# A change to a kernel

A Trainium2 kernel in Tile. Each change is traced through the code before it is run; then its result is given, and at the end why.

## The inputs

From the reference program:

~~~python
D_MODEL = 1024
BATCH = 1
SEQ = 1024
DEPTH = 1
CTX_LEN = 256
GRID_W = 64
HEAD_DIM = 64
GQA_HEADS = 8
GQA_KV_HEADS = 2
GQA_GROUP = GQA_HEADS // GQA_KV_HEADS
DIFF_HEADS = 4
DIFF_V_DIM = 2 * HEAD_DIM
MIX_WIDTH = GQA_HEADS * HEAD_DIM + DIFF_HEADS * DIFF_V_DIM
A_Q_COLS = GQA_HEADS * HEAD_DIM
A_KV_COLS = GQA_KV_HEADS * HEAD_DIM
B_QK_COLS = DIFF_HEADS * 2 * HEAD_DIM
B_V_COLS = DIFF_HEADS * DIFF_V_DIM
QKV_COLS = A_Q_COLS + 2 * A_KV_COLS + 2 * B_QK_COLS + B_V_COLS
Q_BLOCK = 128
ROPE_THETA = 10000.0
N_EXPERTS = 32
TOP_K = 4
D_FF = D_MODEL
SWIGLU_ALPHA = 1.702
SWIGLU_LIMIT = 7.0
EXPERT_BLOCK = 128
N_MOD = 6
EPS = 1e-6
kernel_name = 'hybrid_gqa_diffattn_moe_dit_layer'
_drawn_inputs = setup_inputs
def setup_inputs(seed: int = 0) -> dict:
    key = jax.random.key(seed)
    ks = jax.random.split(key, 21)
    f32 = jnp.float32
    nrm = lambda k, shape, s: jax.random.normal(k, shape, f32) * s
    return {
        'x': nrm(ks[0], (BATCH, SEQ, D_MODEL), 1.0),
        'c': nrm(ks[1], (BATCH, D_MODEL), 1.0),
        'ctx': nrm(ks[2], (BATCH, CTX_LEN, D_MODEL), 1.0),
        'c_ctx': nrm(ks[3], (D_MODEL,), 1.0),
        'w_ada': nrm(ks[4], (DEPTH, D_MODEL, N_MOD * D_MODEL), 0.5 * D_MODEL ** -0.5),
        'b_ada': nrm(ks[5], (DEPTH, N_MOD * D_MODEL), 0.02),
        'g_attn': 1.0 + nrm(ks[6], (DEPTH, D_MODEL), 0.05),
        'w_qkv': nrm(ks[7], (DEPTH, D_MODEL, QKV_COLS), D_MODEL ** -0.5),
        'gqa_q_norm': 1.0 + nrm(ks[8], (DEPTH, HEAD_DIM), 0.05),
        'gqa_k_norm': 1.0 + nrm(ks[9], (DEPTH, HEAD_DIM), 0.05),
        'diff_lambda': nrm(ks[10], (DEPTH, 4, HEAD_DIM), 0.1),
        'diff_subln': 1.0 + nrm(ks[11], (DEPTH, DIFF_V_DIM), 0.05),
        'w_o': nrm(ks[12], (DEPTH, MIX_WIDTH, D_MODEL), MIX_WIDTH ** -0.5),
        'g_ffn': 1.0 + nrm(ks[13], (DEPTH, D_MODEL), 0.05),
        'w_router': nrm(ks[14], (DEPTH, D_MODEL, N_EXPERTS), D_MODEL ** -0.5),
        'b_router': nrm(ks[15], (DEPTH, N_EXPERTS), 0.01),
        'w_in': nrm(ks[16], (DEPTH, N_EXPERTS, D_MODEL, 2 * D_FF), D_MODEL ** -0.5),
        'b_in': nrm(ks[17], (DEPTH, N_EXPERTS, 2 * D_FF), 0.02),
        'w_out': nrm(ks[18], (DEPTH, N_EXPERTS, D_FF, D_MODEL), D_FF ** -0.5),
        'b_out': nrm(ks[19], (DEPTH, N_EXPERTS, D_MODEL), 0.02),
        'g_final': 1.0 + nrm(ks[20], (D_MODEL,), 0.05),
    }
def setup_inputs(seed=0):
    import zlib
    import numpy as np
    out = dict(_drawn_inputs(seed))
    spreads = {}
    factors = {'g_attn': 5.981,
     'gqa_q_norm': 8.0,
     'gqa_k_norm': 8.0,
     'diff_lambda': 3.655,
     'diff_subln': 3.831,
     'b_router': 21.079,
     'b_in': 23.407,
     'b_out': 29.661,
     'g_ffn': 3.292}
    for name, (base, spread) in spreads.items():
        noise = np.random.default_rng([zlib.crc32(name.encode()), seed]).standard_normal(out[name].shape)
        drawn = base * np.exp(spread * noise) if base else spread * noise
        out[name] = __import__('jax').numpy.asarray(drawn.astype(out[name].dtype))
    for name, factor in factors.items():
        out[name] = (out[name] * factor).astype(out[name].dtype)
    return out
~~~

## The kernel

This version passes the check below. Parts that the changes do not touch are left out, as marked.

~~~python
import math
from contextlib import ExitStack
import concourse.bass as bass
import concourse.tile as tile
from concourse import mybir
from concourse.bass import ds
from concourse._compat import with_exitstack
F32 = mybir.dt.float32
F32R = mybir.dt.float32r
BF = mybir.dt.bfloat16
I32 = mybir.dt.int32
U32 = mybir.dt.uint32
# ... lines 13 to 17 left out
D = 1024
# ... lines 19 to 35 left out
class K:
# ... lines 37 to 61 left out
    def split(self, hi, lo, src):
        self.nc.scalar.activation(hi, src, AF.Copy)
# ... lines 64 to 89 left out
    def stage_a(self):
        nc, I, tc = self.nc, self.I, self.tc
        with ExitStack() as ctx:
# ... lines 93 to 127 left out
            def to_cols(t):
                with self.ahead('cols'):
# ... lines 130 to 132 left out
                    if t % 3:
                        nc.scalar.activation(xT[t], pt, AF.Copy)
# ... lines 135 to 149 left out
            def ada_steps(b):
# ... lines 151 to 155 left out
                def step(k):
# ... lines 157 to 163 left out
                    if k == 6:
                        ba.append(bias_rows(b))
# ... lines 166 to 178 left out
            def wload(ci, ks):
                with self.ahead(('w', ci)):
                    kind, c0, n, _ = chunks[ci]
                    res = []
                    for k in ks:
# ... lines 184 to 187 left out
                        nc.scalar.activation(wh[:, :n], w[:, :n], AF.Copy)
                        (nc.gpsimd if ci == 4 else nc.vector).tensor_tensor(
                            wl[:, :n], w[:, :n], wh[:, :n].bitcast(F32), op=OP.subtract)
                        res.append((wh[:, :n], wl[:, :n]))
# ... lines 192 to 231 left out
            for i, n in enumerate(("q", "k")):
                gc = sp.tile([128, 8, 64], F32, name=f"gc{n}")
                gs = sp.tile([128, 8, 64], F32, name=f"gs{n}")
                nc.gpsimd.tensor_mul(gc, tabs["rope_c"], gb[:, i:i + 1, :].to_broadcast([128, 8, 64]))
# ... lines 236 to 238 left out
                for a in range(2):
                    for h in range(2):
                        nc.gpsimd.tensor_mul(gv[:, :, a, h, :], tv[:, :, a, h, :],
                                             sw[:, a, 1 - h, None, :].rearrange("p o f -> p o f").to_broadcast([128, 8, 16]))
                gt[n] = (gc, gs)
            gt["b"] = (tabs["rope_c"], tabs["rope_s"])
            def rope(dst, src, t, which, nh):
# ... lines 246 to 250 left out
                nc.vector.tensor_mul(o3, x3, c[:, t:t + 1, :].to_broadcast([128, nh, 64]))
# ... lines 252 to 254 left out
                for b in range(2):
                    nc.vector.tensor_mul(t5[:, :, :, b, :], x5[:, :, :, 1 - b, :],
                                         s4[:, None, :, b, :].to_broadcast([128, nh, 2, 16]))
# ... lines 258 to 271 left out
            def finish(kind, t, p):
                with self.ahead(('fin', kind)):
# ... lines 274 to 281 left out
                    elif kind == "kava":
# ... lines 283 to 286 left out
                        else:
                            nc.vector.tensor_mul(k3, p[:, :128].rearrange("p (h d) -> p h d", d=64),
                                                 gb[:, 1:2, :].to_broadcast([128, 2, 64]))
                        nc.vector.tensor_mul(k3, k3, y[:, :, None].to_broadcast([128, 2, 64]))
                        nc.scalar.activation(o[:, 128:256], p[:, 128:256], AF.Copy)
# ... lines 292 to 295 left out
                        later.append((step + 3, prep))
                    elif kind == "vb":
                        nc.scalar.activation(o, p, AF.Copy)
                        store(self.vbd[r0:r0 + 128, :], o)
                    elif kind == "qb":
                        rope(o, p, t, "b", 8)
                        store(self.qd[t * 128:t * 128 + 128, 512:], o)
                    elif kind == "qa":
# ... lines 304 to 306 left out
                        nc.vector.tensor_mul(o3, o3, y[:, :, None].to_broadcast([128, 8, 64]))
                        if t == 0:
# ... lines 309 to 311 left out
                            later.append((step + 3, prep))
# ... lines 313 to 338 left out
            for b in (1, 2):
                for h in range(2):
                    for k in range(8):
                        extra.append(lambda b=b, h=h, k=k: ada_sum(b, h, k))
# ... lines 343 to 347 left out
            for ci, (kind, _, _, tiles) in enumerate(chunks):
                nxt = []
                for i, t in enumerate(tiles):
# ... lines 351 to 363 left out
                    if kind in ("qb", "vb"):
                        for _ in range(2):
                            if extra:
                                extra.pop(0)()
                                if len(extra) % 8 == 0:
                                    n = 3 - len(extra) // 8
                                    later.append((step + 1, lambda n=n: ada_row(1 + n // 2, n % 2)))
# ... lines 371 to 383 left out
    def hilo(self, dst, src):
        s3 = src.rearrange("p (h d) -> p h d", d=64)
        self.nc.scalar.activation(dst[:, :, 0, :].bitcast(F32R), s3, AF.Copy)
# ... lines 387 to 396 left out
    def qprep(self, qs, bank, Q, src):
        nc = self.nc
        self.hilo(qs, src)
        for g in range(2):
# ... lines 401 to 403 left out
            nc.scalar.activation(Q[0:64, 0, 4 * g:4 * g + 4, :], p[0:64, :4], AF.Copy)
# ... lines 405 to 407 left out
    def stage_c(self):
        nc, I, tc = self.nc, self.I, self.tc
        with ExitStack() as ctx:
# ... lines 411 to 499 left out
            for u in range(U + 2):
# ... lines 501 to 522 left out
                with self.ahead(('tpv', u < 32)):
                    for g in range(5):
                        w = tw[4 * g:4 * g + 4]
                        if w:
# ... lines 527 to 529 left out
                            nc.scalar.activation(PT[u - 1][:, 4 * g:4 * g + len(w), :], p[:, :len(w)], AF.Copy)
# ... lines 531 to 538 left out
                with self.ahead(('post', u < 34)):
                    if 0 <= u - 2 < 32:
                        nc.vector.tensor_copy(self.mixT[:, i2, t2 * 128:t2 * 128 + 128], pv)
                    elif u - 2 >= 32:
                        ot, sso = OT[t2]
                        nc.scalar.activation(ot[:, i2, :], pv, AF.Copy)
# ... lines 545 to 587 left out
    def norm(self, ot, sso, ml):
# ... lines 589 to 597 left out
        nc.gpsimd.tensor_tensor(ot, ot, self.sg[:, None, :].to_broadcast([128, 4, 128]), op=OP.mult)
    def to_mix(self, p, o, t):
        for h in range(4):
            self.nc.tensor.transpose(p[:, h, :], o[:, h, :], self.ident)
        self.nc.scalar.activation(self.mixT[:, 4:8, t * 128:t * 128 + 128], p[:, :4], AF.Copy)
# ... lines 603 to 605 left out
    def stage_d(self):
        nc, I, tc = self.nc, self.I, self.tc
        with ExitStack() as ctx:
# ... lines 609 to 612 left out
            for j in range(2):
                self.wo.append(self.rt.tile([128, 2, D], F32, name="woc", tag="rout", bufs=2))
# ... lines 615 to 626 left out
            for k in range(8):
# ... lines 628 to 630 left out
                wo.append((wh, wl))
# ... lines 632 to 669 left out
            def shift_logits():
# ... lines 671 to 676 left out
                for k in range(8):
                    nc.tensor.matmul(p[:, 32:64], bc[:, k:k + 1].to_broadcast([128, 128]), wr[:, k, :],
                                     start=k == 0, stop=k == 7)
                nc.vector.tensor_add(cb, p[:, 32:64], br)
            def part_a(t):
# ... lines 682 to 698 left out
                for c in parts:
                    nc.vector.tensor_mul(x1[:, c], pf[:, c], gt1[:, c])
                    nc.vector.tensor_add(x1[:, c], x1[:, c], xr[:, c])
                    sums.append(sp.tile([128, 1], F32, name="s2", tag="s2", bufs=4))
# ... lines 703 to 719 left out
            def main_lists(M4, pos, rec):
# ... lines 721 to 727 left out
                nc.vector.tensor_tensor(V, M4[:, :, None, :].to_broadcast([128, 4, 2, 32]),
                                        val[:, :, :, None].to_broadcast([128, 4, 2, 32]), op=OP.mult)
# ... lines 730 to 744 left out
                late.append(group)
# ... lines 746 to 748 left out
            def part_b(t):
# ... lines 750 to 754 left out
                nc.scalar.activation(ht, pt, AF.Copy)
# ... lines 756 to 778 left out
                nc.vector.tensor_copy(rec[:, :, 0], tok[:, t:t + 1].to_broadcast([128, 4]))
                M4 = sp.tile([128, 4, 32], F32, name="M4", tag="M4", bufs=2)
                nc.vector.tensor_tensor(M4, io4, ixf[:, :, None].to_broadcast([128, 4, 32]), op=OP.is_equal)
# ... lines 782 to 788 left out
                nc.vector.tensor_mul(Mp, M4, pr[:, None, :32].to_broadcast([128, 4, 32]))
# ... lines 790 to 796 left out
                for k in range(4):
# ... lines 798 to 804 left out
                    scat.append(i)
            for t in range(NT):
# ... lines 807 to 809 left out
                if t == NT - 1:
                    early.append(early_lists())
                    for k in range(2, 2 + 4):
                        w = self.ri.tile([128, 2048], F32, name="rin", tag="rin", bufs=8)
                        nc.sync.dma_start(w, rows(I["w_in"], k * 128 * 2048, 128, 2048))
                        self.first.append(w)
# ... lines 816 to 823 left out
                if t == 5:
                    self.first = []
                    for k in range(2):
                        w = self.rt.tile([128, 2 * D], F32, name="rin0", tag="rout", bufs=2)
                        nc.sync.dma_start(w, rows(I["w_in"], k * 128 * 2048, 128, 2048))
                        self.first.append(w)
# ... lines 830 to 858 left out
    def biases(self, sp):
# ... lines 860 to 866 left out
        for c in range(2):
# ... lines 868 to 876 left out
            b = self.bias[:, 768 * c:768 * c + 768]
            nc.scalar.activation(b, raw, AF.Copy)
            for h in (1, 3):
                q = slice(32 * h, 32 * h + 32)
                nc.vector.tensor_sub(b[q, :], raw[q, :], b[q, :].bitcast(F32))
        for h in range(4):
            q = slice(32 * h, 32 * h + 32)
            nc.vector.tensor_copy(self.selm[q, h // 2, :], self.ident[q, q])
    def stage_e(self):
        nc, I, tc = self.nc, self.I, self.tc
        ep = self.ep
        win, wout = I["w_in"], I["w_out"]
        NE = 32
        with ExitStack() as ctx:
            sp = self.pool("e1", ctx=ctx)
            ps = self.pool("eps", space=PSUM, ctx=ctx)
            ctx.enter_context(tc.manual_schedule())
            RAW_IN, RAW_OUT, XG, XT, ACT, H, L, Y, HL = {}, {}, {}, {}, {}, {}, {}, {}, {}
            VAL = {}
            nrin = [len(self.first) - 2]
            NW = 5
            def rin():
                nrin[0] += 1
                if nrin[0] % 9 >= 8:
                    return sp.tile([128, 2048], F32, name="rin", tag="rinx", bufs=1)
                return self.ri.tile([128, 2048], F32, name="rin", tag="rin", bufs=8)
            def load_in(e, ks=range(8), eng=nc.sync):
                RAW_IN.setdefault(e, list(self.first) if e == 0 else [])
                for k in ks:
                    w = rin()
                    eng.dma_start(w, rows(win, (e * 1024 + k * 128) * 2048, 128, 2048))
                    RAW_IN[e].append(w)
            def load_out(e, cs=range(4), eng=nc.sync):
                R = RAW_OUT.setdefault(e, [None] * 4)
                for c in cs:
                    if e == NE - 1:
                        w = rin()
                    else:
                        w = (self.rt if c < 2 else sp).tile([128, 2048], F32, name="rout", tag="rout", bufs=2)
                    eng.dma_start(w.rearrange("p (k n) -> p k n", k=2),
                                  bass.AP(tensor=wout.tensor, offset=wout.offset + (e * 1024 + c * 256) * 1024,
                                          ap=[[1024, 128], [128 * 1024, 2], [1, 1024]]))
                    R[c] = w
            def gather(e):
                gather_main(e)
                gather_left(e)
            def gather_main(e):
                xg = self.xg0 if e == 0 else sp.tile([128, D], F32, name="xg", tag="xg", bufs=1)
                if e > 0:
                    nc.gpsimd.indirect_dma_start(
                        out=xg, out_offset=None, in_=self.h2d[:, :],
                        in_offset=bass.IndirectOffsetOnAxis(ap=self.im[:, e:e + 1], axis=0))
                XG[e] = [xg]
            def gather_left(e):
                xl = sp.tile([128, 2, 256], F32, name="xgl", tag="xgl", bufs=1)
                for u in range(2):
                    nc.gpsimd.indirect_dma_start(
                        out=xl[:, u, :], out_offset=None, in_=self.h2d.rearrange("t (j d) -> (t j) d", j=4),
                        in_offset=bass.IndirectOffsetOnAxis(ap=self.il[:, u, e:e + 1], axis=0))
                XG[e].append(xl)
            def left_lists():
                LL = sp.tile([32, 64, 2], F32, name="LL", tag="xc", bufs=1)
                nc.sync.dma_start(LL, self.lst.rearrange("(e s) c -> e s c", e=32)[:, 128:192, :])
                jc = sp.tile([128, 1], F32, name="jc")
                for j in range(4):
                    nc.vector.memset(jc[32 * j:32 * j + 32, :], float(j))
                cp = sp.tile([32, 4, 128], F32, name="cp", tag="lnl", bufs=1)
                for u in range(2):
                    for c in range(2):
                        nc.vector.tensor_copy(cp[:, 2 * u + c, :].rearrange("p (j s) -> p j s", j=4),
                                              LL[:, None, 32 * u:32 + 32 * u, c].to_broadcast([32, 4, 32]))
                return cp, jc
            def left_lists2(cp, jc):
                p = ring()[:, :128].rearrange("p (k e) -> p k e", k=4)
                for k in range(4):
                    nc.tensor.transpose(p[:, k, :], cp[:, k, :], self.ident[:32, :32])
                for u in range(2):
                    nc.vector.tensor_scalar(self.il[:, u, :], p[:, 2 * u, :], 4.0, jc, op0=OP.mult, op1=OP.add)
                    nc.vector.tensor_copy(self.gl[:, u, :], p[:, 2 * u + 1, :])
            def sel(e, q, n=128):
# ... lines 957 to 966 stand in the diff
                if g == 0:
                    x = self.ap.tile([128, 16, 128], F32R, name="xt", tag="Q0" if e else "kSa")
                    XT[e] = x[:, 0:8], x[:, 8:16], sp.tile([128, 4, 128], F32, name="xc", tag="xc", bufs=1)
                xh, xlo, xc = XT[e]
                p = ring()
                for i in range(4):
                    src = xg[:, 512 * g + 128 * i:512 * g + 128 * i + 128] if g < 2 else \
                        xl[:, i // 2, 128 * (i % 2):128 * (i % 2) + 128]
                    nc.tensor.transpose(p[:, 128 * i:128 * i + 128], src, self.ident)
                p3 = p.rearrange("p (k q) -> p k q", k=4)
                if g < 2:
                    nc.scalar.activation(xh[:, 4 * g:4 * g + 4], p3, AF.Copy)
                    nc.vector.tensor_sub(xlo[:, 4 * g:4 * g + 4], p3, xh[:, 4 * g:4 * g + 4].bitcast(F32))
                else:
                    nc.scalar.activation(xc, p3, AF.Copy)
                    XG.pop(e)
            def split_w(src):
                h = sp.tile([128, 1024], F32R, name="wh", tag="wh", bufs=NW)
                l = sp.tile([128, 1024], F32R, name="wl", tag="wl", bufs=NW)
                nc.scalar.activation(h, src, AF.Copy)
                nc.vector.tensor_tensor(l, src, h.bitcast(F32), op=OP.subtract)
                return h, l
            def in_split(e, i):
                k, h = divmod(i, 2)
                HL["in", e, i] = split_w(RAW_IN[e][k][:, 1024 * h:1024 * h + 1024])
            def out_split(e, k):
                HL["out", e, k] = split_w(RAW_OUT[e][k // 2][:, 1024 * (k % 2):1024 * (k % 2) + 1024])
            def in_mm(e, i):
                k, h = divmod(i, 2)
                if i == 0:
                    H[e] = ps.tile([128, 2048], F32, name="H", tag="H", bufs=1)
                for b in (2 * i, 2 * i + 1) if i < 2 else ():
                    c = 512 * b if b < 3 else 0
                    nc.tensor.matmul(H[e][:, 512 * b:512 * b + 512], sel(e, b // 3), self.bias[:, c:c + 512],
                                     start=True, stop=False)
                wh, wl = HL.pop(("in", e, i))
                xh, xlo, _ = XT[e]
                for b in range(2):
                    c = slice(512 * b, 512 * b + 512)
                    self.mm3(H[e][:, 1024 * h + 512 * b:1024 * h + 512 * b + 512], xh[:, k, :], xlo[:, k, :],
                             wh[:, c], wl[:, c], False, k == 7)
# ... lines 1008 to 1018 stand in the diff
                        o = ls[u][32 * f:32 * f + 32, :]
                        for g in range(2):
                            c = 1024 * g + 256 * f
                            q, c = divmod(c, 1536)
                            nc.tensor.matmul(o[:, 256 * g:256 * g + 256], sel(e, q, 32).bitcast(F32),
                                             self.bias[:, c:c + 256].bitcast(F32), start=g == 0, stop=False,
                                             tile_position=(0, 32 * f))
                    for k in range(8):
                        j, h = divmod(k, 2)
                        for f in range(4):
                            w = RAW_IN[e][k].rearrange("p (g c) -> p g c", g=2)[:, :, 256 * f:256 * f + 256]
                            nc.tensor.matmul(ls[u][32 * f:32 * f + 32, :],
                                             xc[:, 2 * u + h, 32 * j:32 * j + 32], w,
# ... lines 1032 to 1038 stand in the diff
                nc.vector.tensor_scalar(gm, H[e][:, :1024], 7.0, None, op0=OP.min)
                nc.scalar.activation(gm, gm, AF.Gelu_apprx_sigmoid)
                nc.vector.tensor_scalar(ln, H[e][:, 1024:], 7.0, -7.0, op0=OP.min, op1=OP.max)
                A[e] = [gm, ln]
            def act_l(e):
                gm = sp.tile([128, 2, 256], F32, name="gal", tag="gal", bufs=1)
                ln = sp.tile([128, 2, 256], F32, name="lnl", tag="lnl", bufs=1)
                for u in range(2):
                    nc.vector.tensor_scalar(gm[:, u], L[e][u][:, :256], 7.0, None, op0=OP.min)
                    nc.vector.tensor_scalar(ln[:, u], L[e][u][:, 256:], 7.0, -7.0, op0=OP.min, op1=OP.max)
                nc.scalar.activation(gm, gm, AF.Gelu_apprx_sigmoid)
                AL[e] = [gm, ln]
            def act_b(e):
                gm, ln, gl, ll = A[e] + AL[e]
                nc.vector.scalar_tensor_tensor(gm, ln, 1.0, gm, op0=OP.add, op1=OP.mult)
                nc.vector.scalar_tensor_tensor(gl.rearrange("p u c -> p (u c)"), ll.rearrange("p u c -> p (u c)"), 1.0,
                                               gl.rearrange("p u c -> p (u c)"), op0=OP.add, op1=OP.mult)
            def act_cols(e, g):
                gm, gl = A[e][0], AL[e][0]
                if g == 0:
                    x = self.ap.tile([128, 16, 128], F32R, name="at", tag="kSa" if e < NE - 1 else "Q0")
                    ACT[e] = (x[:, 0:8], x[:, 8:16],
                              sp.tile([128, 4, 128], F32, name="ac", tag="ac", bufs=1))
                ah, al, ac = ACT[e]
                p = ring()
                for i in range(4):
                    src = gm[:, 512 * g + 128 * i:512 * g + 128 * i + 128] if g < 2 else \
                        gl[:, i // 2, 128 * (i % 2):128 * (i % 2) + 128]
                    nc.tensor.transpose(p[:, 128 * i:128 * i + 128], src, self.ident)
                p3 = p.rearrange("p (k q) -> p k q", k=4)
                if g < 2:
                    nc.scalar.activation(ah[:, 4 * g:4 * g + 4], p3, AF.Copy)
                    nc.vector.tensor_sub(al[:, 4 * g:4 * g + 4], p3, ah[:, 4 * g:4 * g + 4].bitcast(F32))
                else:
                    nc.scalar.activation(ac, p3, AF.Copy)
                    A.pop(e)
            def out_mm(e, k):
                if k == 0:
                    Y[e] = [ps.tile([128, 512], F32, name="y", tag="y", bufs=2) for _ in range(2)]
                    for b in range(2):
                        nc.tensor.matmul(Y[e][b], sel(e, 1), self.bias[:, 512 + 512 * b:1024 + 512 * b],
                                         start=True, stop=False)
                wh, wl = HL.pop(("out", e, k))
                ah, al, _ = ACT[e]
                for b in range(2):
                    c = slice(512 * b, 512 * b + 512)
# ... lines 1085 to 1091 stand in the diff
                                         sel(e, 1, 32).bitcast(F32),
                                         self.bias[:, 512 + 256 * j:768 + 256 * j].bitcast(F32),
                                         start=True, stop=False, tile_position=(0, 32 * j))
                    for k in range(8):
                        jj, h = divmod(k, 2)
                        for j in range(4):
                            nc.tensor.matmul(p[32 * j:32 * j + 32, 256 * u:256 * u + 256],
                                             ac[:, 2 * u + h, 32 * jj:32 * jj + 32],
                                             RAW_OUT[e][k // 2][:, 1024 * (k % 2) + 256 * j:1024 * (k % 2) + 256 * j + 256],
                                             start=False, stop=k == 7, tile_position=(0, 32 * j))
                beyond(e, unit)
            def result(e):
                y0, y1, yl = Y.pop(e)
                o = sp.tile([128, D], F32, name="o", tag="o", bufs=1)
                for b, y in enumerate((y0, y1)):
                    c = slice(512 * b, 512 * b + 512)
                    nc.vector.scalar_tensor_tensor(o[:, c], y, self.gm[:, e:e + 1], self.gt2[:, c],
                                                   op0=OP.mult, op1=OP.mult)
                ol = sp.tile([128, 2, 256], F32, name="ol", tag="ol", bufs=1)
                for u in range(2):
                    nc.vector.scalar_tensor_tensor(ol[:, u], yl[:, 256 * u:256 * u + 256], self.gl[:, u, e:e + 1],
                                                   self.gt2l, op0=OP.mult, op1=OP.mult)
                sc = [nc.gpsimd.indirect_dma_start(
                    out=self.acc[:, :], out_offset=bass.IndirectOffsetOnAxis(ap=self.im[:, e:e + 1], axis=0),
                    in_=o, in_offset=None, compute_op=OP.add)]
                for u in range(2):
                    nc.gpsimd.memset(spacer, 0.0)
                    i = nc.gpsimd.indirect_dma_start(
                        out=self.acc.rearrange("t (j d) -> (t j) d", j=4),
                        out_offset=bass.IndirectOffsetOnAxis(ap=self.il[:, u, e:e + 1], axis=0),
                        in_=ol[:, u, :], in_offset=None, compute_op=OP.add)
                    for x in sc:
# ... lines 1124 to 1131 stand in the diff
            load_in(1, range(2), nc.gpsimd)
            seq = []
            for e in range(NE + 1):
                if e < NE:
                    seq += [("in", e, i) for i in range(16)]
                if e > 0:
                    seq += [("out", e - 1, k) for k in range(8)]
            done = [0, 0]
            def split_ahead(used=0):
                done[1] += used
                while done[0] < min(len(seq), done[1] + NW):
                    kind, e, i = seq[done[0]]
                    if e not in (RAW_IN if kind == "in" else RAW_OUT):
                        break
                    (in_split if kind == "in" else out_split)(e, i)
                    done[0] += 1
            columns(0, 0)
            split_ahead()
            columns(0, 1)
            for e in range(NE + 1):
                if 0 < e < NE - 1:
                    gather(e + 1)
                for i in range(16 if e < NE else 0):
                    in_mm(e, i)
                    if e > 0 or i < 13:
                        split_ahead(1)
                    else:
                        done[1] += 1
                    if i == RI and e > 1:
                        result(e - 2)
                    if i in ACI and e > 0:
                        act_cols(e - 1, ACI.index(i))
                    if i == 0 and e == 0:
                        LLS = left_lists()
                    if i == 2 and e == 0:
                        left_lists2(*LLS)
                        gather_left(0)
                        load_out(0, range(2, 4), nc.gpsimd)
                    if i in (9, 10) and e == 0:
                        columns(1, i - 9)
# ... lines 1172 to 1184 stand in the diff
                    load_out(e)
                if e == 0:
                    load_out(0, range(2))
# ... lines 1188 to 1195 stand in the diff
                    if e < NE:
                        if k in COLS and e + 1 < NE:
                            columns(e + 1, COLS.index(k))
                        if k == (KAB if e < NE - 1 else 3):
# ... lines 1200 to 1207 stand in the diff
                    left_out(e - 1)
                    if e < NE:
                        if e < NE - 1:
                            load_out(e)
                        split_ahead()
            result(NE - 1)
    def overflow(self):
        nc, I, tc = self.nc, self.I, self.tc
        with ExitStack() as ctx:
            sp = self.pool("o1", ctx=ctx)
            ps = self.pool("ops", space=PSUM, ctx=ctx)
            one = sp.tile([1, 128], F32, name="one1")
            nc.vector.memset(one, 1.0)
            n = nc.values_load(self.on[0:1, 0:1], min_val=0, max_val=32)
            with tc.For_i(0, n, 1) as i:
                ev = nc.values_load(self.oe[0:1, ds(i, 1)], min_val=0, max_val=31, engines=[mybir.EngineType.SP])
                rv = nc.values_load(self.orow[0:1, ds(i, 1)], min_val=0, max_val=32 * SLOTS - 128,
                                    engines=[mybir.EngineType.SP])
                ll = sp.tile([128, 2], F32, name="oll")
                nc.sync.dma_start(ll, self.lst[ds(rv, 128), :])
                b = sp.tile([1, 3072], F32, name="ob")
                nc.sync.dma_start(b[:, :2048], I["b_in"][0, ds(ev, 1), :])
                nc.sync.dma_start(b[:, 2048:], I["b_out"][0, ds(ev, 1), :])
                ix = sp.tile([128, 1], I32, name="oix")
                nc.vector.tensor_copy(ix, ll[:, 0:1])
                xg = sp.tile([128, D], F32, name="oxg")
                nc.gpsimd.indirect_dma_start(out=xg, out_offset=None, in_=self.h2d[:, :],
                                             in_offset=bass.IndirectOffsetOnAxis(ap=ix[:, 0:1], axis=0))
                def cols(src):
                    c = sp.tile([128, 8, 128], F32, name="oc", tag="oc", bufs=2)
                    for g in range(2):
                        p = ps.tile([128, 4, 128], F32, name="oT", tag="oT", bufs=2)
                        for k in range(4):
                            s = 128 * (4 * g + k)
                            nc.tensor.transpose(p[:, k, :], src[:, s:s + 128], self.ident)
                        nc.scalar.activation(c[:, 4 * g:4 * g + 4, :], p, AF.Copy)
                    return c
                xc = cols(xg)
                H = ps.tile([128, 2048], F32, name="oH")
                for j in range(4):
                    nc.tensor.matmul(H[:, 512 * j:512 * j + 512], one, b[:, 512 * j:512 * j + 512], start=True, stop=False)
                for k in range(8):
                    w = sp.tile([128, 2048], F32, name="ow", tag="ow", bufs=4)
                    nc.sync.dma_start(w, I["w_in"][0, ds(ev, 1), 128 * k:128 * k + 128, :].rearrange("o p n -> (o p) n"))
                    for j in range(4):
                        nc.tensor.matmul(H[:, 512 * j:512 * j + 512], xc[:, k, :], w[:, 512 * j:512 * j + 512],
                                         start=False, stop=k == 7)
                gm = sp.tile([128, D], F32, name="ogm")
                sg = sp.tile([128, D], F32, name="osg")
                ln = sp.tile([128, D], F32, name="oln")
                nc.vector.tensor_scalar(gm, H[:, :1024], 7.0, None, op0=OP.min)
                nc.scalar.activation(sg, gm, AF.Sigmoid, scale=1.702)
                nc.vector.tensor_scalar(ln, H[:, 1024:], 7.0, -7.0, op0=OP.min, op1=OP.max)
                nc.vector.tensor_mul(sg, gm, sg)
                nc.vector.scalar_tensor_tensor(gm, ln, 1.0, sg, op0=OP.add, op1=OP.mult)
                ac = cols(gm)
                y = ps.tile([128, 1024], F32, name="oy")
                for j in range(2):
                    nc.tensor.matmul(y[:, 512 * j:512 * j + 512], one, b[:, 2048 + 512 * j:2560 + 512 * j],
                                     start=True, stop=False)
                for k in range(8):
                    w = sp.tile([128, 2048], F32, name="ow", tag="ow", bufs=4)
                    nc.sync.dma_start(w[:, :1024], I["w_out"][0, ds(ev, 1), 128 * k:128 * k + 128, :].rearrange("o p n -> (o p) n"))
                    for j in range(2):
                        nc.tensor.matmul(y[:, 512 * j:512 * j + 512], ac[:, k, :], w[:, 512 * j:512 * j + 512],
                                         start=False, stop=k == 7)
                o = sp.tile([128, D], F32, name="oo")
                nc.vector.scalar_tensor_tensor(o, y, ll[:, 1:2], self.gt2, op0=OP.mult, op1=OP.mult)
                nc.gpsimd.indirect_dma_start(out=self.acc[:, :],
                                             out_offset=bass.IndirectOffsetOnAxis(ap=ix[:, 0:1], axis=0),
                                             in_=o, in_offset=None, compute_op=OP.add)
    def final(self):
        nc, I = self.nc, self.I
        with ExitStack() as ctx:
            sp = self.pool("f1", ctx=ctx)
            gf = sp.tile([128, D], F32, name="gfin")
            nc.sync.dma_start(gf, bcast_row(I["g_final"], 0, D))
            out = self.out.rearrange("o t d -> (o t) d")
            y = []
            for t in range(NT):
                y.append(sp.tile([128, D], F32, name="y", tag="y", bufs=8))
# ... lines 1289 to 1299 left out
def layer(ctx, tc, I, out, dbg=None, stages="acdef"):
# ... lines 1301 to 1321 left out
    with ExitStack() as mctx:
# ... lines 1323 to 1326 left out
        with tc.using_default_side("right"):
            k.rt = k.pool("ring")
# ... lines 1329 to 1366 left out
~~~

## The check

Each version is built for the chip and then run in the instruction-level simulator with its race detector on. The run must end, and the outputs must be finite and agree with the reference within bounds. A version can fail by a data race, a semaphore race, a deadlock, NaN or inf, wrong values, a read of memory that it has not written, or a refusal by the build. The simulator fills memory that was never written with NaN and refuses most reads of bytes that still belong to an earlier tile. Tile gives a tile its slot at its first write; tiles of one tag take their slots in the order in which the code first writes them, while other ready work may be reordered; a deadlock over slots is found when the kernel is built.

## Change 1, to the kernel above

~~~diff
--- before.py
+++ after.py
@@ -957,10 +957,6 @@
                 return self.selm[:, q, e:e + 1].to_broadcast([128, n])
             def ring():
                 return ps.tile([128, 512], F32, name="r", tag="r", bufs=2)
-            def blank():
-                p = ring()
-                nc.scalar.activation(p, zero.to_broadcast([128, 512]), AF.Copy)
-                return p
             def columns(e, g):
                 xg = XG[e][0]
                 xl = XG[e][1] if g == 2 else None
@@ -1008,11 +1004,11 @@
             def beyond(e, unit):
                 with tc.If(VAL[e] > 128):
                     unit(0)
-                    with tc.If(VAL[e] > 160):
+                    with tc.If(VAL[e] > 160, preferred_fallthrough_block=False):
                         unit(1)
             def left_in(e):
                 xc = XT[e][2]
-                ls = L[e]
+                ls = L[e] = [ring(), ring()]
                 VAL[e] = nc.tensor.value_load(self.cnt[0:1, e:e + 1], min_val=0, max_val=1024)
                 def unit(u):
                     for f in range(4):
@@ -1032,7 +1028,7 @@
                                              start=False, stop=k == 7, tile_position=(0, 32 * f))
                 beyond(e, unit)
             A, AL = {}, {}
-            COLS, KB, ACI, RI, LB, KAB = (1, 3, 4), 5, (3, 5, 7), 1, 11, 6
+            COLS, ACI, RI, LI, KAB = (1, 3, 4), (3, 5, 7), 1, 13, 6
             def act_a(e):
                 gm = sp.tile([128, D], F32, name="ga", tag="ga", bufs=1)
                 ln = sp.tile([128, D], F32, name="ln", tag="ln", bufs=1)
@@ -1085,7 +1081,8 @@
                     self.mm3(Y[e][b], ah[:, k, :], al[:, k, :], wh[:, c], wl[:, c], False, k == 7)
             def left_out(e):
                 ac = ACT[e][2]
-                p = Y[e][2]
+                p = ring()
+                Y[e].append(p)
                 def unit(u):
                     for j in range(4):
                         nc.tensor.matmul(p[32 * j:32 * j + 32, 256 * u:256 * u + 256],
@@ -1124,8 +1121,6 @@
                         tc.declare_no_dep(i.ins, x.ins, reason="an expert's tokens are distinct, and so are the dummies")
                     sc.append(i)
             spacer = sp.tile([1, 1], F32, name="spacer")
-            zero = sp.tile([128, 1], F32, name="zero")
-            nc.vector.memset(zero, 0.0)
             gather_main(0)
             load_in(0, range(6, 8), nc.gpsimd)
             gather_main(1)
@@ -1172,13 +1167,16 @@
                     if i == 11 and e == 0:
                         columns(0, 2)
                         gather_left(1)
-                    if i == LB:
-                        L[e] = [blank(), blank()]
+                    if i == LI and e > 0:
+                        left_in(e)
+                    if i == LI + 1 and e > 0:
+                        act_l(e)
                 if e == NE:
                     result(e - 2)
                 if e < NE:
+                    if e == 0:
+                        left_in(0)
                     act_a(e)
-                    left_in(e)
                 if e + 1 < NE:
                     load_in(e + 1, range(8) if e else range(2, 8))
                 if e == NE - 1:
@@ -1188,8 +1186,6 @@
                     act_l(0)
                     split_ahead()
                     columns(1, 2)
-                elif e < NE:
-                    act_l(e)
                 for k in range(8 if e > 0 else 0):
                     out_mm(e - 1, k)
                     split_ahead(1)
@@ -1200,8 +1196,6 @@
                             act_b(e)
                         if e == NE - 1 and k in (5, 6, 7):
                             act_cols(e, (5, 6, 7).index(k))
-                    if k == KB:
-                        Y[e - 1].append(blank())
                 if e == 0:
                     act_b(e)
                 if e > 0:
~~~

### Trace

**Step 1. The hunks, in order.**
- Hunk 1: `blank()` is removed. It took a PSUM tile of tag `r` (128 × 512 fp32, one 2 KiB bank, `bufs=2`) and wrote zeros over all of it on ScalarE.
- Hunk 2a: the inner `tc.If(VAL[e] > 160)` gains `preferred_fallthrough_block=False`.
- Hunk 2b: `left_in` takes `L[e] = [ring(), ring()]` itself, two tiles of tag `r`.
- Hunk 3: `KB` and `LB` are dropped, `LI = 13` is added.
- Hunk 4: `left_out` takes `p = ring()` and appends it to `Y[e]`.
- Hunk 5: the SBUF tile `zero` and its memset are removed.
- Hunk 6: for `e > 0`, `left_in(e)` moves to `i == 13` and `act_l(e)` to `i == 14`. `left_in(0)` stands before `act_a(0)`.
- Hunk 7: the later `act_l(e)` for `e > 0` is removed.
- Hunk 8: the blank for `Y[e - 1]` at `k == KB` is removed.

**Step 2. Names.** `zero`, `blank`, `KB` and `LB` have no remaining use in the printed lines. `Y[e - 1]` holds two tiles from `out_mm(e - 1, 0)`, and `left_out(e - 1)` appends the third, so `y0, y1, yl = Y.pop(e)` still unpacks. PSUM is unchanged: `H` 4 banks, `y` 2, `r` 2, 8 in all.

**Step 3. Who writes `L[e][u]`?** The only writers left are the matmuls in `unit(u)` of `left_in`:
- `o = ls[u][32 * f:32 * f + 32, :]`, columns `256 * g` on, `start=g == 0`
- then `nc.tensor.matmul(ls[u][32 * f:32 * f + 32, :], ...)` for k = 0..7

With f = 0..3 and g = 0..1, `unit(u)` covers all 128 × 512 elements of `ls[u]`. But `beyond` runs `unit(0)` only under `tc.If(VAL[e] > 128)` and `unit(1)` only under `tc.If(VAL[e] > 160)`.

**Step 4. Who reads `L[e][u]`?** `act_l` has no condition:
`nc.vector.tensor_scalar(gm[:, u], L[e][u][:, :256], 7.0, None, ...)` and `nc.vector.tensor_scalar(ln[:, u], L[e][u][:, 256:], ...)` for u = 0 and 1. Before the change the `blank()` write stood ahead of these reads on every path. After it three cases remain:
- count ≤ 128: neither tile is written, both are read
- count 129..160: `L[e][1]` is unwritten and read
- count > 160: both are written

**Step 5. Is a count ≤ 160 reached?** `self.cnt` is filled in lines left out. Its use beside lists of 128 main slots and slots `128:192` in `left_lists` marks it as tokens routed to expert e. The routed pairs number 1024 × 4 = 4096 over 32 experts, a mean of 128. All counts above 160 would need at least 32 × 161 = 5152 pairs, more than 4096. Some expert therefore skips `unit(1)`. At least one count is also at most the mean, 128, so some expert skips both units. This holds for any seed.

**Step 6. What is in those banks at the read?** Tag `r` has two slots, used in turn.
- e = 0: `left_lists2` takes a ring tile at i = 2, `columns(1, 0)` at i = 9, `columns(1, 1)` at i = 10, `columns(0, 2)` at i = 11. `L[0][0]` and `L[0][1]` then follow into the banks last held by the i = 10 and i = 11 tiles. Each of those was fully written by four transposes.
- e = 15: `act_cols(14, 0..2)` at i = 3, 5, 7 take three ring tiles. `L[15]` at i = 13 takes the banks of the i = 5 and i = 7 tiles.
- e = 31: the same, with `act_cols(30, ·)`.

On a skipped branch the VectorE read meets bytes last written under an earlier tile's name. The check refuses most reads of bytes that still belong to an earlier tile.

**Step 7. The third tile of `Y`.** `left_out` writes `p[32 * j:32 * j + 32, 256 * u:256 * u + 256]` only inside `beyond`. `result` reads `yl[:, 256 * u:256 * u + 256]` for both u with no condition. With count ≤ 160, columns 256..511 are never written under this tile, and with count ≤ 128 neither half is. The multiply by `self.gl[:, u, e:e + 1]` might give zero for dummy slots, yet the read itself is of foreign bytes. For a given expert this comes after the `act_l` read of step 4.

**Step 8. Do the moved calls have their inputs?** `left_in(e)` at i = 13 reads `XT[e][2]` and `RAW_IN[e][0..7]`.
- `xc` for e = 1 is written by `columns(1, 2)` in trip 0, and for e ≥ 2 by `columns(e, 2)` at k = 4 of trip e − 1.
- `RAW_IN[e]` is loaded by `load_in(e + 1, ...)` in the trip before.
- `left_in(0)` follows `columns(0, 2)` at i = 11, and `RAW_IN[0]` has six tiles from `self.first` plus `load_in(0, range(6, 8))`.

All are written before the read.

**Step 9. Slots: can they lock?**
- `gal` (bufs 1) of expert e − 1 is last read by `act_cols(e - 1, 2)` at i = 7; the new tile is written at i = 14.
- `lnl` of e − 1 is last read by `act_b(e - 1)` in trip e − 1.
- The ring tile `p` of `left_out(e - 1)` is read by `result(e - 1)` at i = 1 of trip e + 1, ahead of the next ring users at i = 3 and 5.
- `L[e]` holds both slots from i = 13 to i = 14, and the next ring user is `columns(e + 1, 0)` at k = 1.
- Last trips: at e = 31 `act_cols(31, ·)` at k = 5, 6, 7 precede `left_out(30)`. At e = 32 `result(30)` frees that slot, `left_out(31)` takes one, `result(31)` reads it.

Every release precedes, in code order, the write that needs the slot, so no cycle forms.

**Step 10. Matmuls of `left_in` between `in_mm(e, 13)` and `in_mm(e, 14)`.** The groups of `H[e]` are still open in their four banks. The Trainium skill, "PSUM — Partial Sum Buffer", states that a first matmul clears written-bits only in the bank holding its output, on the quadrants it writes. `L[e]` lies in the two `r` banks, so the sums in `H` survive. Within `ls[u]`, g = 0 clears the quadrant and g = 1 overwrites on cleared bits, as intended.

**Step 11. Waits that left with `blank()`.** The ScalarE write carried the wait on the earlier ring tile's readers. That wait now falls on the matmuls inside the `If`; the lines show no manual semaphore to miscount. The first write of three tiles now sits in a conditional block. How the builder treats that, and the new keyword, the Trainium skill does not say; a branch-layout preference does not alter which unit runs.

**Step 12. Weighing.** No deadlock, bank conflict or missing input was found. The fault of steps 3 to 6 is certain on every schedule, because the counts sum to 4096 and cannot all exceed 160. The first expert with count ≤ 160 will read `L[e][1]`, or `L[e][0]` when its count is ≤ 128, in `act_l`, from a bank still holding an earlier tile's transposes. The read in `result` ranks second. A build refusal over a first write inside `If` is possible but rests on no printed line. The forecast is a refused read of stale PSUM.

Verdict before the run: it reads memory that it has not written, or goes out of bounds (chance of passing: 6 in 100).

### Result

The version read memory that it had not written, or went out of bounds.

~~~text
RuntimeError: Attempt to read data for psum tensor r_10569 (id: 686) accessed memory that's potentially conflicting with
  - r_10511 (line 959, id: 684)
~~~

## Trying a fix

Steps 3 to 6 found this fault: `r_10569` is a tag `r` tile whose writers all sit inside `beyond`, and `r_10511` is the earlier `ring()` tile, made at line 959, whose bytes remain. Step 7's tile needs the same cure: an unconditional write of the whole bank ahead of `beyond`.

~~~diff
--- before.py
+++ after.py
@@ -1010,4 +1010,6 @@
                 xc = XT[e][2]
                 ls = L[e] = [ring(), ring()]
+                for p in ls:
+                    nc.vector.memset(p, 0.0)
                 VAL[e] = nc.tensor.value_load(self.cnt[0:1, e:e + 1], min_val=0, max_val=1024)
                 def unit(u):
@@ -1084,4 +1086,5 @@
                 p = ring()
                 Y[e].append(p)
+                nc.vector.memset(p, 0.0)
                 def unit(u):
                     for j in range(4):
~~~

Both `L[e]` tiles and the third tile of `Y[e]` now get all 512 columns written on every path, before the branches, so `act_l` and `result` read their own bytes. Where a unit runs, its `start` matmuls still overwrite the zeros. Slots are first taken outside the `If`, in the same code order, with no new space. The remaining risk is a slot or ordering fault in the moved calls that the first fault hid; steps 8 and 9 found none. Chance of passing: 87 in 100.

The patched version passed the check.

The pass confirms that zeroing both `L[e]` tiles and the tile of `left_out` on every path cures the fault; the patched version was not run on a chip. The second memset was not tested alone. The removed zero-fill returns on VectorE, so the matmuls wait for it; the later placement stays. In the forecast, "its `start` matmuls still overwrite the zeros" is half right for `left_in`: at `g == 1` the first matmul has `start=False` and overwrites on cleared bits.

## Why change 1 failed

The rule is that, for most reads, bytes read unconditionally need a write under the same tile on every path. It comes from the check, which refuses most reads of bytes that still belong to an earlier tile. Before the change `blank()` gave that write ahead of both `act_l` and `result`.

The Trainium skill, "PSUM — Partial Sum Buffer", states that bytes a matmul does not write keep their old data and stay readable. On a chip the stale `L` values would be dropped, since `left_out` skips the same unit. Stale `yl` times `self.gl` is added into `self.acc`, and the harm there depends on dummy gates and rows set in left-out lines (not run).

The trace in hindsight. Steps 3 to 5 decided it: conditional writers, unconditional readers, and 4096 below 5152.

Step 9 is false in "Every release precedes, in code order, the write that needs the slot". Tag `ac` has `bufs=1`, and at e = 31 `act_cols(31, 2)` writes the new `ac` at k = 7, before `left_out(30)` reads the old one. No cycle forms, and the build accepted it. Its sentence on `L[e]` is also too wide. `L[0]` is taken after the `i` loop, and the next ring user is then `columns(1, 2)`; at e = 31 the next ring user is `act_cols(31, 0)` at k = 5. Both come after the `act_l` that reads the tiles, so the conclusion on these slots stands.

Step 8 leaves out that two of the eight tiles of `RAW_IN[1]` are loaded before the loop by `load_in(1, range(2), nc.gpsimd)`, not in the trip before; its conclusion stands.

Step 5 inferred the meaning of `self.cnt` from its use in printed lines, since the lines that fill it are left out. Step 6 assumed strict alternation of the two slots; the message confirms an earlier `r` tile, not which call made it. It names no reader either; `act_l` is likely, since it comes before `result` for the same expert.

The first run settles the doubt of steps 11 and 12: it got past the build, so the builder accepts the keyword and a first write inside `If`. The patched version keeps the keyword and the moved calls, and its pass bears out that these bring no further fault under the check. The read in `result` is not shown by either run.

To carry over. When a change removes a zero-fill of a pooled tile, list the remaining writers and their `tc.If` conditions. If a reader is unconditional, check by counting whether the inputs can skip the branch that writes those bytes.
